# A change to a kernel

A Trainium2 kernel in raw Bass. Each change is traced through the code before it is run; then its result is given, and at the end why.

## The inputs

From the reference program:

~~~python
D_MODEL = 1024
BATCH = 1
SEQ = 512
DEPTH = 2
N_Q_HEADS = 8
N_KV_HEADS = 2
HEAD_DIM = 64
ATTN_WIDTH = N_Q_HEADS * HEAD_DIM
KV_WIDTH = N_KV_HEADS * HEAD_DIM
WINDOW = 128
ATTN_BLOCK = 128
GMLP_GROUPS = 4
GMLP_GROUP_DIM = 128
GMLP_WIDTH = GMLP_GROUPS * GMLP_GROUP_DIM
CHUNK = 128
SPLITS = (ATTN_WIDTH, KV_WIDTH, KV_WIDTH, ATTN_WIDTH,
          GMLP_WIDTH, GMLP_WIDTH, GMLP_WIDTH, D_MODEL, D_MODEL)
IN_WIDTH = sum(SPLITS)
ALPHA = (2 * DEPTH) ** 0.25
BETA = (8 * DEPTH) ** -0.25
LN_EPS = 1e-5
NSA_HEADS = 8
NSA_GROUPS = 2
NSA_HPG = NSA_HEADS // NSA_GROUPS
CMP_LEN = 32
CMP_STRIDE = 16
CMP_HIDDEN = 256
SEL_BLK = 64
N_SEL = 16
WINDOW_2 = 512
DSA_HEADS = 8
DSA_KV_RANK = 128
IDX_HEADS = 8
IDX_DIM = 64
DSA_TOPK = 256
DIFF_HEADS = 8
DIFF_DIM = 64
D_FF = 4 * D_MODEL
NUM_BUCKETS = 32
MAX_DISTANCE = 128
REL_HEADS = NSA_HEADS + DSA_HEADS
QBLK = 128
N_EVEN = (DEPTH + 1) // 2
N_ODD = DEPTH // 2
ALPHA_2 = (2 * DEPTH) ** 0.25
BETA_2 = (8 * DEPTH) ** -0.25
def setup_inputs(seed=0):
    out = dict(first_inputs(seed))
    for name, value in second_inputs(seed + 1).items():
        if name != "x":
            out[name + "_2"] = value
    return out
def setup_inputs(seed=0):
    import zlib
    import numpy as np
    out = dict(_drawn_inputs(seed))
    spreads = {}
    factors = {'b_in': 8.0,
     'attn_sinks': 8.0,
     'gmlp_ln_g': 8.0,
     'gmlp_ln_b': 8.0,
     'w_spatial': 2.811,
     'b_spatial': 8.0,
     'ada_b_2': 3.633,
     'nsa_pe_k_2': 8.0,
     'nsa_w1_k_2': 3.494,
     'nsa_w2_k_2': 3.588,
     'dsa_kv_norm_2': 8.0,
     'diff_subln_2': 8.0}
    for name, (base, spread) in spreads.items():
        noise = np.random.default_rng([zlib.crc32(name.encode()), seed]).standard_normal(out[name].shape)
        drawn = base * np.exp(spread * noise) if base else spread * noise
        out[name] = __import__('jax').numpy.asarray(drawn.astype(out[name].dtype))
    for name, factor in factors.items():
        out[name] = (out[name] * factor).astype(out[name].dtype)
    return out
~~~

## The kernel

This version passes the check below. Parts that the changes do not touch are left out, as marked.

~~~python
from contextlib import ExitStack
import math
import numpy as np
import concourse.bass as bass
from concourse import mybir
ALU = mybir.AluOpType
ACT = mybir.ActivationFunctionType
F32 = mybir.dt.float32
F32R = mybir.dt.float32r
AX_X = mybir.AxisListType.X
P = 128
S = 512
NT = S // P
D = 1024
KT = D // P
DEPTH = 2
HEADS = 8
HD = 64
# ... lines 19 to 28 left out
NCMP = 31
# ... lines 30 to 32 left out
SPLITS = 3
# ... lines 34 to 41 left out
KOFF = (0, 512, 896, 1152)
# ... lines 43 to 57 left out
def shape_constants():
    ident = np.eye(P, dtype=np.float32)
# ... lines 60 to 73 left out
        self.bank, self.full = index % BANKS, index + 1
class Job:
    pass
class Plan:
    def __init__(self):
        self.units, self.order, self.count = {}, [], {"act": 0, "dve": 0, "z": 0}
        self.chunks, self.parts, self.part_of, self.used = [], [], {}, 0
        self.jobs = []
        self.cur = {"z": 0, "p": 0, "s": 0, "m": 0, "r": 0, "pt": 0, "o": 0}
    def unit(self, key, who, n=1):
        self.count[who] += n
        u = Unit(len(self.order), who, self.count[who])
        assert key not in self.units, key
        self.units[key] = u
        self.order.append(u)
        return u
    def load(self, name, free):
        self.chunks.append([name, free])
    def part(self, chunk, key, src=("plain", 0), kt=KT, used=None):
# ... lines 93 to 97 left out
    def dense(self, key, who, chunk, src=("plain", 0), kt=KT):
        self.unit(key, who)
        self.part(chunk, key, src, kt)
    def job(self, kind, h, l=0, m=0):
        j = Job()
        j.kind, j.h, j.l, j.m, j.J = kind, h, l, m, len(self.jobs)
        j.slot = j.J % 4 if kind == "swa" else (j.J - 2 * HEADS) % ZSLOTS
        j.key = (kind, l, h, m)
# ... lines 106 to 112 left out
        j.before = None
# ... lines 114 to 155 left out
        j.ptn = len(whos)
PAIRS = (0, 4, 1, 5, 2, 6, 3, 7)
def make_plan():
    pl = Plan()
# ... lines 160 to 166 left out
    pl.swa = []
# ... lines 168 to 198 left out
        jobs = [pl.job("swa", h, l) for h in PAIRS]
# ... lines 200 to 251 left out
    pl.phase = [len(pl.parts)]
    for kind in range(2):
# ... lines 254 to 260 left out
    jobs = [pl.job(kind, h) for h in PAIRS for kind in ("cmp", "sel", "win")]
    jobs += [pl.job("dsa", h) for h in range(8)]
    pl.even = jobs
# ... lines 264 to 275 left out
    jobs = [pl.job("diff", h, m=m) for h in range(8) for m in range(2)]
    pl.odd = jobs
# ... lines 278 to 287 left out
def steps(pl, jobs):
    n = len(jobs)
    for i, j in enumerate(jobs):
        j.before = None
# ... lines 292 to 295 left out
    for s in range(n + 2):
# ... lines 297 to 299 left out
            pl.t_units(jobs[s])
        if 0 <= s - 2 < n:
# ... lines 302 to 309 stand in the diff
        for t in (2 * c, 2 * c + 1):
            pl.dense(("mo", i, t), "dve", ("mo", i, c), ("plain", t % 2))
def mlp(pl, i):
    for half in range(2):
        for c in range(8 * half, 8 * half + 8):
            pl.load(("m1", i, c), None)
            for t in (2 * c, 2 * c + 1):
# ... lines 317 to 319 left out
        for c in range(4):
            for t in (2 * c, 2 * c + 1):
                pl.unit(("m2", i, half, t), "dve")
# ... lines 323 to 348 left out
class Steps:
    def __init__(self, eng, sem):
        self.eng, self.sem, self.n = eng, sem, 0
    def step(self, ins):
        self.n += 1
        return ins.then_inc(self.sem, 1)
    def settle(self):
        self.eng.wait_ge(self.sem, self.n)
def two_blocks(nc, a, out):
    pl = make_plan()
    u = pl.units
    bias_rows = nc.dram_tensor("bias_rows", (16, P, TW), F32, kind="Internal").ap()
    with ExitStack() as ctx:
        def sb(name, cols):
            return ctx.enter_context(nc.sbuf_tensor(name, [P, cols], F32))
        def sem(name):
            return ctx.enter_context(nc.semaphore(name))
        cols = sb("cols", N_A + N_B + N_C)
# ... lines 367 to 373 stand in the diff
        recips = sb("recips", 4 * ZSLOTS)
        esink = sb("esink", 4 * ZSLOTS)
        sinks = sb("sinks", 2 * HEADS)
        nsinks = sb("nsinks", 2 * HEADS)
        stats = sb("stats", 4 * 6 + 4 * 2 + 4)
        cact = sb("cact", KT)
        ones = sb("ones", 1)
        ccols = sb("ccols", 4 * 32)
        small = sb("small", 8)
        eps = sb("eps", 1)
# ... lines 384 to 395 left out
        lo32, lo_r = at("lo32", HL0, KT * S), at("lo_r", HL0, KT * S, F32R)
# ... lines 397 to 403 left out
        def H(t):
            return tile(lo32, t)
# ... lines 406 to 411 left out
        def M(t):
            return tile(mix, t)
# ... lines 414 to 431 left out
        def A(off, n=S):
            return R(A0 + off, n)
# ... lines 434 to 445 left out
        m8 = A(small0 + 1472, 24)
        e_tmp = small0 + 1504
# ... lines 448 to 455 stand in the diff
        work_at = {1: PT_AT, 2: PT_AT + 256, 3: PT_AT + 640}
        selm_at = {1: 2560, 2: 2816, 3: 3200}
# ... lines 458 to 484 left out
        psum_full = sem("psum_full")
        act_drained = sem("act_drained")
        dve_drained = sem("dve_drained")
# ... lines 488 to 493 left out
        o_drained = sem("o_drained")
# ... lines 495 to 520 left out
        std_ready, var_ready = sem("std_ready"), sem("var_ready")
        lat_done, relu_ready, isc_used = sem("lat_done"), sem("relu_ready"), sem("isc_used")
        future_used, iw_ready, gates_ready = sem("future_used"), sem("iw_ready"), sem("gates_ready")
        mask_in, x_whole = sem("mask_in"), sem("x_whole")
        warm = sem("warm")
# ... lines 526 to 532 stand in the diff
        drained_by = {"act": act_drained, "dve": dve_drained, "z": z_ready}
        def freed(eng, token):
            kind, n = token
            if kind == "unit":
                eng.wait_ge(psum_full, u[n].full)
# ... lines 538 to 541 left out
        def full(eng, key):
            eng.wait_ge(psum_full, u[key].full)
            return psum[:, u[key].bank, :]
        def taken(eng, key):
            eng.wait_ge(drained_by[u[key].who], u[key].drained)
# ... lines 547 to 677 left out
        def _(pe):
            made = [0]
            def begin(key):
                unit = u[key]
                assert unit.index == made[0], (key, unit.index, made[0])
                made[0] += 1
                if unit.index >= BANKS:
                    before = pl.order[unit.index - BANKS]
                    pe.wait_ge(drained_by[before.who], before.drained)
                return psum[:, unit.bank, :]
            part = [0]
            def multiply(o, chunk, op, first=True, last=True):
# ... lines 690 to 694 left out
                hi, lo = (r[:, (q % SPLITS) * PART:(q % SPLITS + 1) * PART] for r in (w_hi, w_lo))
                for k in range(kt):
# ... lines 697 to 699 left out
                    mm = nc.tensor.matmul(o, lo[:, w], op[0](k), start=False, stop=last and k == kt - 1)
                mm.then_inc(psum_full if token[0] == "unit" else part_used, 1)
            def dense(key, chunk, op):
                multiply(begin(key), chunk, op)
            def ada(n):
                o = begin(("ada", n))
                pe.wait_ge(acc_ready, n + 1)
                acc = R(acc_at + (n % 2) * 256, 256)
# ... lines 708 to 719 stand in the diff
                            pe.wait_ge(w_lo_ready, q + j + 1)
                        c = ((q + j) % SPLITS) * PART + k * P
                        hi, lo = w_hi[:, c:c + P], w_lo[:, c:c + P]
                        nc.tensor.matmul(banks[j], hi, op[0](k), start=k == 0, stop=False, skip_group_check=True)
                        nc.tensor.matmul(banks[j], hi, op[1](k), start=False, stop=False, skip_group_check=True)
                        mm = nc.tensor.matmul(banks[j], lo, op[0](k), start=False, stop=k == KT - 1,
                                              skip_group_check=True)
                        if k == KT - 1:
                            mm.then_inc(psum_full, 1)
            def turn(key, src):
                o = begin(key)
                for tt in range(NT):
                    mm = nc.tensor.transpose(o[:, tt * P:(tt + 1) * P], src[:, tt * P:(tt + 1) * P], ident[:, :])
                mm.then_inc(psum_full, 1)
            def scores(j):
# ... lines 735 to 738 left out
                if j.kind == "swa":
                    q, k = R(b1_q + t * S)[hf, :], R(b1_k)[hf, :]
                    for i in range(2):
                        o = begin(("S", j.J, i))
                        c = 0
                        for qb in (2 * i, 2 * i + 1):
                            k0 = max(0, qb - 1) * P
                            n = (qb + 1) * P - k0
                            mm = emit(o, c, q[:, qb * P:(qb + 1) * P], k[:, k0:k0 + n], n)
                            c += n
                        mm.then_inc(psum_full, 1)
                elif j.kind == "cmp":
                    o = begin(("S", j.J, 0))
                    q = A(e_q + t * S)[hf, :]
                    for qb in range(4):
                        mm = emit(o, qb * NCMP, q[:, qb * P:(qb + 1) * P], kcT[hf, :], NCMP)
                    mm.then_inc(psum_full, 1)
                else:
# ... lines 757 to 763 left out
                    for i, qbs in enumerate(((0, 2), (1,), (3,))):
                        o = begin(("S", j.J, i))
                        c = 0
                        for qb in qbs:
                            n = (qb + 1) * P
                            mm = emit(o, c, q[:, qb * P:(qb + 1) * P], k[:, 0:n], n)
                            c += n
                        mm.then_inc(psum_full, 1)
            def transposes(j):
# ... lines 773 to 785 left out
                for i, moves in enumerate(plan):
                    o = begin(("T", j.J, i))
                    for src, dst in moves:
                        n = NCMP if j.kind == "cmp" else P
                        mm = nc.tensor.transpose(o[0:n, dst:dst + P], z[:, src:src + n], ident[:, :])
                    mm.then_inc(psum_full, 1)
            def values(j):
                if not j.has_pt:
                    return
                if j.new_o and j.o >= 2:
                    pe.wait_ge(o_drained, j.o - 1)
# ... lines 797 to 801 left out
                if j.kind == "swa":
                    v = R(b1_v).rearrange("p (b f) -> p b f", b=4)
                    for qb in range(4):
                        mm = nc.tensor.matmul(bank[hf, qb * P:(qb + 1) * P], v[:, qb, hf], pt[:, qb * P:(qb + 1) * P],
                                              start=True, stop=qb == 0)
                        if qb:
                            mm = nc.tensor.matmul(bank[hf, qb * P:(qb + 1) * P], v[:, qb - 1, hf],
                                                  pt[:, 512 + (qb - 1) * P:512 + qb * P], start=False, stop=True)
                elif j.kind == "cmp":
                    mm = nc.tensor.matmul(bank[hf, :], vct[0:NCMP, hf], pt[0:NCMP, 0:512], start=True, stop=False,
                                          skip_group_check=True)
                else:
                    for kb in range(4):
# ... lines 815 to 819 left out
                        elif j.kind == "dsa":
                            v = A(e_ckv).rearrange("p (b f) -> p b f", b=4)[:, kb, :]
                            o, start, stop = bank[:, kb * P:512], kb == 0, kb == 3
                        else:
                            v = A(o_v + j.h * S + kb * P, P)
                            o, start, stop = bank[:, kb * P:512], kb == 0, kb == 3
                        mm = nc.tensor.matmul(o, v, pt[:, KOFF[kb]:KOFF[kb] + n], start=start, stop=stop,
                                              skip_group_check=True)
                mm.then_inc(pv_done, 1)
            def after(j):
                if j.kind == "dsa":
                    pe.wait_ge(o_drained, j.o + 1)
                    pe.wait_ge(uv_in, 16)
                    o = begin(("uv", j.h))
# ... lines 834 to 844 stand in the diff
                for s in range(len(jobs) + 2):
                    if s + AHEAD < len(jobs):
# ... lines 847 to 856 left out
            def first_mean(n):
                pe.wait_ge(sum_ready, 8 * n + 3)
                average(6, M(7), True, True).then_inc(stat_full, 1)
            def early_squares(n):
                pe.wait_ge(sum_ready, 8 * n + 4)
                average(7, M(0), True, False)
                pe.wait_ge(sum_ready, 8 * n + 5)
                average(7, M(2), False, False)
            def last_stats(n):
                pe.wait_ge(sum_ready, 8 * n + 8)
                average(6, M(1), True, False)
                average(7, M(4), False, False)
                pe.wait_ge(ln_centered, 8 * n + 8)
                average(6, X(7), False, True).then_inc(stat_full, 1)
                pe.wait_ge(ln_squared, 8 * n + 7)
# ... lines 872 to 880 stand in the diff
                        first_mean(n)
                    if t == 6:
                        early_squares(n)
                last_stats(n)
            pe.wait_ge(x_in, 80)
            for k in range(KT):
                o = begin(("xT", k))
                for tt in range(NT):
                    mm = nc.tensor.transpose(o[:, tt * P:(tt + 1) * P],
                                             lo32[:, tt * D + k * P:tt * D + (k + 1) * P], ident[:, :])
                mm.then_inc(psum_full, 1)
            pe.wait_ge(memsets, 5)
            pe.wait_ge(vec_in, 16 * N_VEC)
            for i, n in enumerate((N_A, N_B, N_C)):
                o = begin(("vec", i))
                nc.tensor.transpose(o[:, 0:n], mix[0:n, i * P:(i + 1) * P], ident[0:n, 0:n]).then_inc(psum_full, 1)
            pe.wait_ge(tab_in, 32)
            tab, hot = mix[0:BUCKETS + 1, 384:400], mix[0:BUCKETS + 1, 512:512 + TW]
            for i, (c, n) in enumerate(((0, 512), (512, 128))):
                o = begin(("bias", i))
                nc.tensor.matmul(o[0:16, 0:n], tab, hot[:, c:c + n], start=True, stop=True).then_inc(psum_full, 1)
            X_OP, H_OP = operand(hi_r, x_lo), operand(hi_r, lo_r)
            for l in range(DEPTH):
# ... lines 904 to 920 left out
                for g in range(4):
                    mm = nc.tensor.transpose(o[:, g * P:(g + 1) * P], ws_raw[:, g * P:(g + 1) * P], ident[:, :])
                mm.then_inc(psum_full, 1)
                pe.wait_ge(act_drained, u[("vg", l, 3)].drained)
                for tt in range(NT):
                    o = begin(("vgT", l, tt))
                    for t in range(4):
                        mm = nc.tensor.transpose(o[:, t * P:(t + 1) * P], ga(t)[:, tt * P:(tt + 1) * P], ident[:, :])
# ... lines 929 to 942 left out
                for g in range(4):
                    o = begin(("sp", l, g))
                    for c in range(NT):
                        vn = R(b1_vn + c * S)
                        mm = nc.tensor.matmul(o[:, c * P:(c + 1) * P], vn[:, g * P:(g + 1) * P],
# ... lines 948 to 1030 left out
            for h in range(8):
                hf = slice((h % 2) * HD, (h % 2) * HD + HD)
                o = begin(("ql", h))
                nc.tensor.matmul(o, ukT[hf, (h // 2) * P:(h // 2 + 1) * P], A(e_dq + (h // 2) * S)[hf, :],
                                 start=True, stop=True).then_inc(psum_full, 1)
            pe.wait_ge(rp_ready, 8)
            for kind in range(2):
                halves = [begin(("hid", kind, half)) for half in range(2)]
                for kc in range(2):
                    w = arrived(pe, ("w1", kind, kc))
                    for half in range(2):
                        for k in range(KT):
                            c = rp_at + kind * 992 + (8 * kc + k) * 62
                            mm = nc.tensor.matmul(halves[half][:, 0:62], w[:, k, half * P:(half + 1) * P],
                                                  mix[:, c:c + 62], start=kc == 0 and k == 0,
                                                  stop=kc == 1 and k == KT - 1)
                        if kc == 1:
                            mm.then_inc(psum_full, 1)
                    if kc == 0:
                        mm.then_inc(part_used, 1)
            taken(pe, ("hid", 1, 1))
            o = begin("kcT")
            for g in range(2):
                for half in range(2):
                    mm = nc.tensor.matmul(o[g * HD:(g + 1) * HD, 0:NCMP], w2kv[:, half * HD:(half + 1) * HD],
                                          hid[:, half * 62 + g * NCMP:half * 62 + (g + 1) * NCMP],
                                          start=half == 0, stop=half == 1)
            mm.then_inc(psum_full, 1)
            o = begin("vct")
            for g in range(2):
                for half in range(2):
                    mm = nc.tensor.matmul(o[0:NCMP, g * HD:(g + 1) * HD],
# ... lines 1063 to 1065 left out
            mm.then_inc(psum_full, 1)
            taken(pe, "vct")
            taken(pe, "ckvT")
            attention(pl.even)
            last_dense(("mo", 0), 2, H_OP, 3)
            mlp_pe(0, 4)
            dense_pair([("oq", 0), ("oq", 1)], [("oq", 0)] * 2, H_OP, 5)
            for name in ("oq", "ok", "ov"):
                for t in range(2 if name == "oq" else 0, KT):
                    dense((name, t), (name, t // 2), H_OP)
                    if name == "ov" and t:
                        taken(pe, ("ov", t - 1))
                        turn(("ovT", t - 1), A(o_tmp + ((t - 1) % 2) * S))
# ... lines 1079 to 1086 stand in the diff
                    pe.wait_ge(x_ready, k + 1)
                for tt in range(NT):
                    o = begin(("y", tt, c))
                    for k in range(4):
                        mm = nc.tensor.transpose(o[:, k * P:(k + 1) * P], X(4 * c + k)[:, tt * P:(tt + 1) * P], ident[:, :])
                    mm.then_inc(psum_full, 1)
            assert made[0] == len(pl.order) and part[0] == len(pl.parts)
# ... lines 1094 to 1101 left out
        def _(act):
            def sqrt(out_, in_, bias):
                nc.scalar.activation(out_, in_, ACT.Sqrt, bias=bias).then_inc(std_ready, 1)
            def drain(key, dst, func=ACT.Copy, bias=0.0, scale=1.0, m=slice(0, P), n=slice(0, S)):
                o = full(act, key)
                nc.scalar.activation(dst, o[m, n], func, bias=bias, scale=scale).then_inc(act_drained, 1)
            fed = [0]
            def feed(upto, limit):
                while fed[0] < min(upto, limit, len(pl.parts)):
                    q = fed[0]
                    name, src, _, _ = pl.parts[q]
                    view = arrived(act, name)
                    if q >= SPLITS:
                        freed(act, pl.parts[q - SPLITS][3])
                    nc.scalar.activation(part_view(w_hi, q), part_source(view, src), ACT.Copy).then_inc(w_hi_ready, 1)
                    fed[0] += 1
            limit = [pl.phase[0]]
            def pace(key):
                feed(pl.part_of[key] + 1 + SPLITS, limit[0])
            def dense(key, dst, func=ACT.Copy, bias=0.0, scale=1.0):
                pace(key)
                drain(key, dst, func, bias, scale)
            def round_tiles(src, tiles=range(KT), ready=None):
                for t in tiles:
                    if ready:
                        ready(t)
                    nc.scalar.activation(tile(hi_r, t), src(t), ACT.Copy).then_inc(hi_ready, 1)
            act.dma_start(ident[:, :], a["ident"]).then_inc(x_in, 16)
# ... lines 1130 to 1208 left out
            def last_dense(key, n):
                for t in range(6):
                    pace(key + (t,))
                warm_up()
                mean_copy(n)
                squares(n, range(6))
                pace(key + (6,))
                squares(n, (6,))
                pace(key + (7,))
                squares(n, (7,))
                offset_d(n)
# ... lines 1220 to 1294 left out
            for qb in range(1, 4):
                n = (qb + 1) * P
                for j in range(8):
# ... lines 1298 to 1300 left out
                    drain(("I", qb, j), mix[:, c:c + n], ACT.Relu, n=slice(0, n))
# ... lines 1302 to 1307 left out
            act.wait_ge(act_drained, u["vc"].drained)
# ... lines 1309 to 1314 left out
            for v_, k_, tmp, at_v, at_k in (("vs", "ks", e_tmp, e_vs, e_ks), ("vw", "kw", e_tmp + S, e_vw, e_kw)):
                dense(v_, A(tmp))
                dense(k_, A(at_k))
                drain(v_ + "T", A(at_v))
# ... lines 1319 to 1321 left out
            for h in range(8):
                drain(("ql", h), A(e_ql + h * S))
            act.wait_ge(psum_full, u[("ql", 7)].full)
            act.dma_start(w_uv, a["dsa_w_uv_2"][0].rearrange("r h d -> r (h d)")).then_inc(uv_in, 16)
            for kind in range(2):
                for half in range(2):
                    c = (2 * kind + half) * 62
# ... lines 1329 to 1334 stand in the diff
                for s in range(len(jobs) + 2):
                    if s + AHEAD < len(jobs):
                        exps(jobs[s + AHEAD])
                    if s < len(jobs):
                        drain_t(jobs[s])
# ... lines 1340 to 1358 stand in the diff
            def mlp_act(i):
                for half in range(2):
                    for t in range(16 * half, 16 * half + 16):
# ... lines 1362 to 1366 left out
                        drain(("m1", i, t), M(t % 8), ACT.Relu)
                    for t in range(0, 6 if half else 8, 2):
                        last = pl.part_of[("m2", i, half, t + 1)]
                        for q in range(last - 3, last + 1):
                            feed(q + 1 + SPLITS, limit[0])
# ... lines 1372 to 1375 left out
                feed(last + 1, limit[0])
                squares(n, range(3, 6))
                feed(last + 2, limit[0])
                squares(n, (6,))
                feed(last + 3, limit[0])
                squares(n, (7,))
# ... lines 1382 to 1393 stand in the diff
                name = ("oq", "ok", "ov")[i]
                for t in range(KT):
                    if name == "ov" and t >= 2:
                        act.wait_ge(psum_full, u[("ovT", t - 2)].full)
                    dst = A(at_ + t * S) if name != "ov" else A(o_tmp + (t % 2) * S)
                    dense((name, t), dst, scale=-HD ** -0.5 if i == 0 else 1.0)
# ... lines 1400 to 1409 stand in the diff
                c = vec_b(3, "ln_b", t)
                nc.scalar.activation(X(t), X(t), ACT.Identity, bias=cols[:, c:c + 1]).then_inc(x_ready, 1)
            for tt in range(NT):
                drain(("y", tt, 1), hi32[:, tt * D + S:(tt + 1) * D])
        @block.vector
        def _(dve):
            own = Steps(dve, dve_own)
            v = nc.vector
            stds = [0]
            def drain(key, dst, m=slice(0, P), n=slice(0, S)):
                o = full(dve, key)
                v.tensor_copy(dst, o[m, n]).then_inc(dve_drained, 1)
            def ada_sum(n):
                w = arrived(dve, ("ada", n))
                if n >= 2:
                    dve.wait_ge(psum_full, u[("ada", n - 2)].full)
                acc = R(acc_at + (n % 2) * 256, 256)
                own.step(v.tensor_scalar(acc, w[:, 0, :], cact[:, 0:1], None, ALU.mult))
                for k in range(1, KT):
                    own.settle()
                    ins = v.scalar_tensor_tensor(acc, w[:, k, :], cact[:, k:k + 1], acc, ALU.mult, ALU.add)
# ... lines 1431 to 1434 left out
            def ada_drain(n):
                o = full(dve, ("ada", n))
                b = N_A + 2 * n
                v.tensor_tensor(adac[:, 2 * n:2 * n + 2], o[:, 0:2], cols[:, b:b + 2], ALU.add).then_inc(dve_drained, 1)
# ... lines 1439 to 1444 left out
            limit = [pl.phase[0]]
            def feed(upto):
                while fed[0] < min(upto, limit[0], len(pl.parts)):
                    q = fed[0]
                    name, src, _, _ = pl.parts[q]
                    i, _ = arrival[name]
                    view = slot_view(i, pieces(name)[0])
                    dve.wait_ge(w_hi_ready, q + 1)
                    v.tensor_tensor(part_view(w_lo, q), part_source(view, src), part_view(w_hi, q).bitcast(F32),
                                    ALU.subtract).then_inc(w_lo_ready, 1)
                    fed[0] += 1
            def pace(key):
                feed(pl.part_of[key] + 1 + SPLITS)
            def rest_tiles(i, src, dst, tiles=range(KT)):
                for t in tiles:
                    dve.wait_ge(hi_ready, 8 * i + t + 1)
                    v.tensor_tensor(tile(dst, t), src(t), HI(t), ALU.subtract).then_inc(op_ready, 1)
# ... lines 1462 to 1466 left out
            def biased(j):
# ... lines 1468 to 1471 left out
                if j.kind == "cmp":
# ... lines 1473 to 1475 left out
                    bias = biasc.rearrange("p (h b n) -> p h b n", b=4, h=8)[:, j.h, :, :]
# ... lines 1477 to 1504 left out
                for i, qbs in enumerate(((0, 2), (1,), (3,))):
                    o = full(dve, ("S", j.J, i))
                    c = 0
                    for qb in qbs:
                        n, at = (qb + 1) * P, ZOFF[qb]
                        zz, bias = z[:, at:at + n], table[:, S - n:S]
# ... lines 1511 to 1519 left out
            def normalise(j):
# ... lines 1521 to 1553 left out
                for qb, c, n in spans:
                    zz, rr = z[:, c:c + n], stat4(recips, j, qb)
                    if j.kind == "diff" and j.m:
                        z0 = zbuf(pl.jobs[j.J - 1])[:, c:c + n]
                        v.scalar_tensor_tensor(zz, zz, rr, z0, ALU.mult, ALU.add).then_inc(s_ready, 1)
                    else:
                        v.tensor_scalar(zz, zz, rr, None, ALU.mult).then_inc(s_ready, 1)
            def drain_t(j):
# ... lines 1562 to 1565 left out
                drain(("T", j.J, 1), ptbuf(j)[:, 512:896], n=slice(0, 384))
            def outputs(j):
# ... lines 1568 to 1571 left out
                if j.kind == "swa":
                    t = j.h % 4
                    zt = za[:, t * S:(t + 1) * S]
                    v.tensor_tensor(zt, zt, bank, ALU.mult).then_inc(o_drained, 1)
                    dve.wait_ge(o_drained, j.o + 1)
                    both_parts(zt, tile(q_hi, t), tile(za_lo, t)).then_inc(ya_ready, 1)
                elif j.kind == "win":
                    v.tensor_copy(M(j.h % 4), bank).then_inc(o_drained, 1)
                elif j.kind == "dsa":
                    if j.h >= 2:
                        dve.wait_ge(psum_full, u[("uv", j.h - 2)].full)
# ... lines 1583 to 1594 stand in the diff
                    biased(jobs[i])
                    normalise(jobs[i - 1])
                for s in range(len(jobs) + 2):
                    if s + AHEAD < len(jobs):
                        biased(jobs[s + AHEAD])
                    if s + AHEAD - 1 < len(jobs):
                        normalise(jobs[s + AHEAD - 1])
                    if s < len(jobs):
# ... lines 1603 to 1610 stand in the diff
                    v.tensor_tensor(X(t), X(t), stat_row(), ALU.subtract).then_inc(ln_centered, 1)
            def layer_norm(n, operand_at=None):
                dve.wait_ge(d_squared, n + 1)
                dve.wait_ge(stat_full, 3 * n + 3)
                v.tensor_tensor(dev_row(), psum[:, 7, :], M(3), ALU.subtract).then_inc(var_taken, 1)
                dve.wait_ge(d_copied, n + 1)
                for t in (6, 7):
                    own.step(v.tensor_tensor(X(t), X(t), stat_row(), ALU.subtract))
                stds[0] += 1
                dve.wait_ge(std_ready, stds[0])
                own.step(v.reciprocal(dev_row(), dev_row()))
                own.settle()
# ... lines 1623 to 1630 left out
                for t in range(KT + 1):
                    if t < KT:
                        if t < 6:
                            dve.wait_ge(ln_shifted, 6 * n + t + 1)
                        v.scalar_tensor_tensor(dst(t), X(t), gain[:, off + t:off + t + 1], dev_row(),
                                               ALU.mult, ALU.mult).then_inc(ln_scaled, 1)
# ... lines 1637 to 1642 left out
            for k in range(1, KT, 2):
                drain(("xT", k), X(k))
# ... lines 1645 to 1647 left out
            for i, (c, n) in enumerate(((0, N_A), (N_A, N_B), (N_A + N_B, N_C))):
                drain(("vec", i), cols[:, c:c + n], n=slice(0, n))
            dve.wait_ge(const_in, 48)
            v.tensor_scalar(nsinks[:, :], sinks[:, :], -1.0, None, ALU.mult).then_inc(nsink_ready, 1)
# ... lines 1652 to 1854 left out
            def residual(key, n, gate, first, norm=None):
                for t in range(KT):
# ... lines 1857 to 1873 left out
                    v.scalar_tensor_tensor(X(t), o, adac[:, gate + t:gate + t + 1], X(t), ALU.mult, ALU.add)\
                        .then_inc(dve_drained, 1)
# ... lines 1876 to 1907 left out
            residual(("mo", 0), 2, ADA["g1"], True, 2)
            layer_norm(2, (4, lo_r))
            mlp_dve(0)
            dve.wait_ge(ada_ready, 4)
            for name in ("oq", "ok", "ov"):
                for t in range(KT):
                    pace((name, t))
                    if name == "ov" and t:
                        drain(("ovT", t - 1), A(o_v + (t - 1) * S))
            drain(("ovT", 7), A(o_v + 7 * S))
            dve.wait_ge(lam_sem, 16)
            for i in range(2):
                v.tensor_tensor_reduce(out=lam_tmp[:, i * HD:(i + 1) * HD],
# ... lines 1921 to 1926 stand in the diff
            dve.wait_ge(lam_ready, 1)
            own.step(v.tensor_tensor(small[:, 6:7], lamc[:, 3:4], lamc[:, 2:3], ALU.subtract))
            own.settle()
            own.step(v.tensor_scalar(small[:, 6:7], small[:, 6:7], -LAMBDA_INIT, None, ALU.add))
# ... lines 1931 to 1940 stand in the diff
            for tt in range(NT):
                drain(("y", tt, 0), hi32[:, tt * D:tt * D + S])
        @block.gpsimd
        def _(pool):
            g = nc.gpsimd
            def norm_sums(n, key):
# ... lines 1947 to 1950 left out
                for t in range(4):
                    taken(pool, key + (t,))
# ... lines 1953 to 1967 left out
            def prescale(n):
                c = 32 * (n - 1) + 16
                for t in range(KT):
                    pool.wait_ge(ln_scaled, 8 * n + t + 1)
                    g.tensor_tensor(X(t), X(t), dev_row(), ALU.mult).then_inc(x_normed, 1)
                for t in range(KT):
                    pool.wait_ge(x_normed, 8 * (n - 1) + t + 1)
                    g.tensor_scalar(X(t), X(t), ccols[:, c + t:c + t + 1], ccols[:, c + 8 + t:c + 9 + t],
                                    ALU.mult, ALU.add).then_inc(res_scaled, 1)
            def column_products(n):
# ... lines 1978 to 1984 left out
                g.tensor_tensor(ccols[:, c:c + 8], gain, scale, ALU.mult).then_inc(ccols_ready, 1)
                g.tensor_tensor(ccols[:, c + 8:c + 16], offset, scale, ALU.mult).then_inc(pool_own, 1)
                pool.wait_ge(pool_own, 8 + n)
                g.tensor_tensor(ccols[:, c + 8:c + 16], ccols[:, c + 8:c + 16], shift, ALU.add).then_inc(ccols_ready, 1)
# ... lines 1989 to 2000 stand in the diff
                    pool.wait_ge(vn_norm, 4 * l + tt + 1)
                    g.tensor_tensor(vn, vn, lng_row, ALU.mult).then_inc(pool_own, 1)
# ... lines 2003 to 2006 left out
                for t in range(4):
                    taken(pool, ("zg", l, t))
                    zg = R(b1_zg + t * S)
                    g.tensor_tensor(zg, zg, ug[:, t * S:(t + 1) * S], ALU.mult).then_inc(uz_ready, 1)
                pool.wait_ge(psum_full, u[("g", l, 15)].full)
                for t in range(KT):
                    g.tensor_tensor(X(t), tile(x_lo, t).bitcast(F32), HI(t), ALU.add).then_inc(x_whole, 1)
                for t in range(KT):
                    c = vec_a(l, "b_out", t)
                    pool.wait_ge(x_whole, 8 * l + t + 1)
                    g.tensor_scalar(X(t), X(t), ALPHA, cols[:, c:c + 1], ALU.mult, ALU.add).then_inc(res_scaled, 1)
                if l == 1:
                    column_products(1)
                    column_products(2)
# ... lines 2021 to 2027 stand in the diff
                    n, c = (8 * (qb + 1)) - 1, S - (qb + 1) * P + 31
                    at_ = (tables[ti] * 4 + qb) * NCMP
                    g.tensor_copy(biasc[:, at_:at_ + n], tbuf(ti)[:, c:c + 16 * (n - 1) + 1:16]).then_inc(bc_ready, 1)
            norm_sums(2, ("mo", 0))
# ... lines 2032 to 2036 left out
            pool.wait_ge(psum_full, u[("oq", 0)].full)
            pool.dma_start(lam_in, bcast(a["diff_lam_2"], 256)).then_inc(lam_sem, 16)
            norm_sums(4, ("mo", 1))
# ... lines 2040 to 2060 left out
~~~

## The check

Each version is built for the chip and then run in the instruction-level simulator with its race detector on. The run must end, and the outputs must be finite and agree with the reference within bounds. A version can fail by a data race, a semaphore race, a deadlock, NaN or inf, wrong values, a read of memory that it has not written, or a refusal by the build. The simulator fills memory that was never written with NaN and refuses most reads of bytes that still belong to an earlier tile. The race detector takes semaphore waits and drains, with what follows from them, as order. Queue order serves between TensorE's matmuls and transposes, except in the row-tile case below; on another engine it does not order a compute instruction's write after an earlier compute instruction's read, whatever the distance. It also counts as data races, when nothing orders them, two engines on one PSUM bank and 32-partition quadrant, reads included; two matmuls from different row tiles of one tiling mode into one bank and quadrant; and two Pool instructions in which different Q7 cores both read or both write the same 16 partitions, the cores being counted from each operand's start partition. A wait on an engine's compute instruction covers its earlier compute instructions. Most reads of SBUF or PSUM bytes last written under another tensor's name are refused, padding included.

## Change 1, to the kernel above

~~~diff
--- before.py
+++ after.py
@@ -302,8 +302,18 @@
             j = jobs[s - 2]
             if j.kind == "dsa":
                 pl.unit(("uv", j.h), "act")
-            if j.kind == "diff" and j.m:
-                pl.unit(("ms", j.h), "dve")
+            if (j.kind, j.h, j.m) == ("diff", 5, 1):
+                pl.unit("msA", "act")
+            if (j.kind, j.h) == ("diff", 6) and j.m:
+                for h in range(3):
+                    pl.unit(("rb", h), "dve")
+            if (j.kind, j.h, j.m) == ("diff", 7, 0):
+                for h in range(3, 6):
+                    pl.unit(("rb", h), "dve")
+    if jobs[0].kind == "diff":
+        pl.unit("msB", "act")
+        pl.unit(("rb", 6), "dve")
+        pl.unit(("rb", 7), "dve")
 def mixer_out(pl, i):
     for c in range(4):
         pl.load(("mo", i, c), None)
@@ -367,7 +377,7 @@
         adac = sb("adac", 2 * 48)
         ident = sb("ident", P)
         mean_w = sb("mean_w", P)
-        head_w = sb("head_w", P)
+        head_w = sb("head_w", 15)
         tril = sb("tril", P)
         negm = sb("negm", 4 * ZSLOTS)
         sums = sb("sums", 4 * ZSLOTS)
@@ -448,8 +458,10 @@
         e_olat, w_uv = 2048, A(3072, S)
         uk_raw, future = A(1040, 512), A(1552, P)
         rp_at, relu_at = 2048, 2048
-        o_q, o_k, o_v, o_sq = 0, 4096, 8192, 12288
+        o_q, o_k, o_v, o_sel = 0, 4096, 8192, 12288
         o_tmp = 13312
+        sel = A(o_sel, 8 * P)[0:HEADS, :]
+        head_rms = [A(o_tmp + i * S)[0:HEADS, :] for i in range(2)]
         lam_in = A(14336, 256)
         lam_tmp = A(14592, 128)
         lamc = small[:, 0:4]
@@ -526,7 +538,7 @@
         ya_ready, ccols_ready = sem("ya_ready"), sem("ccols_ready")
         selm_ready, rp_ready = sem("selm_ready"), sem("rp_ready")
         hidden_ready = sem("hidden_ready")
-        sq_ready, o_normed = sem("sq_ready"), sem("o_normed")
+        sq_ready, rms_ready, sel_ready = sem("sq_ready"), sem("rms_ready"), sem("sel_ready")
         lam_ready, lam_dots = sem("lam_ready"), sem("lam_dots")
         y_out = sem("y_out")
         dve_own, pool_own = sem("dve_own"), sem("pool_own")
@@ -708,12 +720,14 @@
                 for t in range(2):
                     mm = nc.tensor.matmul(o[:, t:t + 1], acc[:, t * P:(t + 1) * P], ones[:, :], start=True, stop=True)
                 mm.then_inc(psum_full, 1)
-            def dense_pair(keys, chunks, op, i):
+            def dense_pair(keys, chunks, op, i, between=None):
                 banks = [begin(key) for key in keys]
                 q = part[0]
                 part[0] += 2
                 assert [pl.parts[q + j][0] for j in range(2)] == chunks
                 for k in range(KT):
+                    if k == 6 and between:
+                        between()
                     pe.wait_ge(op_ready, 8 * i + k + 1)
                     for j in range(2):
                         if k == 0:
@@ -834,11 +848,27 @@
                     hf = (j.h % 2) * HD
                     nc.tensor.matmul(o[hf:hf + HD, :], w_uv[:, j.h * HD:(j.h + 1) * HD], A(e_olat + (j.h % 2) * S),
                                      start=True, stop=True).then_inc(psum_full, 1)
-                if j.kind == "diff" and j.m:
-                    pe.wait_ge(sq_ready, j.h + 1)
-                    o = begin(("ms", j.h))
-                    nc.tensor.matmul(o, head_w[:, :], A(o_sq + (j.h % 2) * S), start=True, stop=True)\
-                        .then_inc(psum_full, 1)
+                if (j.kind, j.h, j.m) == ("diff", 5, 1):
+                    mean_squares("msA", range(6))
+                if (j.kind, j.h, j.m) == ("diff", 6, 1):
+                    for h in range(3):
+                        spread(h)
+                if (j.kind, j.h, j.m) == ("diff", 7, 0):
+                    for h in range(3, 6):
+                        spread(h)
+            def mean_squares(key, heads):
+                o = begin(key)
+                for h in heads:
+                    pe.wait_ge(sq_ready, h + 1)
+                    mm = nc.tensor.matmul(o[0:HEADS, :], head_w[:, 7 - h:15 - h], H(h), start=h == heads[0],
+                                          stop=h == heads[-1])
+                mm.then_inc(psum_full, 1)
+            def spread(h, o=None):
+                if o is None:
+                    o = begin(("rb", h))
+                pe.wait_ge(rms_ready, 2 if h >= 6 else 1)
+                nc.tensor.matmul(o, sel[:, h * P:(h + 1) * P], head_rms[h >= 6], start=True, stop=True)\
+                    .then_inc(psum_full, 1)
             def attention(jobs):
                 for j in jobs[:AHEAD]:
                     scores(j)
@@ -872,9 +902,9 @@
                 average(7, M(6), False, False)
                 pe.wait_ge(ln_squared, 8 * n + 8)
                 average(7, M(7), False, True).then_inc(stat_full, 1)
-            def last_dense(key, n, op, i=None):
+            def last_dense(key, n, op, i=None, between=None):
                 if i is not None:
-                    dense_pair([key + (0,), key + (1,)], [key + (0,)] * 2, op, i)
+                    dense_pair([key + (0,), key + (1,)], [key + (0,)] * 2, op, i, between)
                 for t in range(0 if i is None else 2, KT):
                     dense(key + (t,), key + (t // 2,), op)
                     if t == 5:
@@ -1079,8 +1109,15 @@
             taken(pe, ("ov", 7))
             turn(("ovT", 7), A(o_tmp + S))
             taken(pe, ("ovT", 7))
+            pe.wait_ge(memsets, 6)
+            pe.wait_ge(sel_ready, 1)
             attention(pl.odd)
-            last_dense(("mo", 1), 4, H_OP, 6)
+            mean_squares("msB", (6, 7))
+            last_banks = [begin(("rb", h)) for h in (6, 7)]
+            def last_heads():
+                spread(6, last_banks[0])
+                spread(7, last_banks[1])
+            last_dense(("mo", 1), 4, H_OP, 6, last_heads)
             mlp_pe(1, 7)
             for c in range(2):
                 for k in range(4 * c, 4 * c + 4):
@@ -1329,6 +1366,18 @@
                     drain(("hid", kind, half), hid[:, c:c + 62], ACT.Gelu_apprx_tanh, n=slice(0, 62))
             drain("kcT", kcT, n=slice(0, NCMP))
             drain("vct", vct[0:NCMP, :], m=slice(0, NCMP), n=slice(0, P))
+            def root(key, i):
+                o = full(act, key)
+                nc.scalar.activation(head_rms[i], o[0:HEADS, :], ACT.Sqrt, bias=eps[0:HEADS, :])\
+                    .then_inc(act_drained, 1)
+            def closing(i, last_job):
+                act.wait_ge(psum_full, u[("T", last_job.J, last_job.ptn - 1)].full)
+                limit[0] = pl.phase[1] if i == 0 else len(pl.parts)
+                feed(pl.phase[i] + SPLITS, limit[0])
+                if i == 0:
+                    for t in range(4):
+                        act.wait_ge(o_drained, pl.even[6 * t + 5].o + 1)
+                    round_tiles(M, range(4))
             def attention(jobs):
                 for j in jobs[:AHEAD]:
                     exps(j)
@@ -1340,19 +1389,26 @@
                     if 0 <= s - 1 < len(jobs) and jobs[s - 1].kind == "diff" and jobs[s - 1].m:
                         h = jobs[s - 1].h
                         act.wait_ge(o_drained, jobs[s - 1].o + 1)
-                        if h >= 2:
-                            act.wait_ge(psum_full, u[("ms", h - 2)].full)
-                        nc.scalar.activation(A(o_sq + (h % 2) * S), M(h), ACT.Square).then_inc(sq_ready, 1)
+                        nc.scalar.activation(H(h), M(h), ACT.Square).then_inc(sq_ready, 1)
                     if 0 <= s - 2 < len(jobs) and jobs[s - 2].kind == "dsa":
                         h = jobs[s - 2].h
                         m = slice((h % 2) * HD, (h % 2) * HD + HD)
                         drain(("uv", h), M(4 + h // 2)[m, :], m=m)
+                    if s == 14 and jobs[s].kind == "diff":
+                        root("msA", 0)
+                    if s == len(jobs) - 1:
+                        closing(int(jobs[s].kind == "diff"), jobs[s])
             attention(pl.even)
-            def mixed(i, key, ready):
-                act.wait_ge(psum_full, u[key].full)
-                limit[0] = pl.phase[1] if i == 0 else len(pl.parts)
-                feed(pl.phase[i] + SPLITS, limit[0])
-                round_tiles(M, ready=ready)
+            def mixed(i):
+                if i == 0:
+                    taken(act, ("uv", 7))
+                    round_tiles(M, range(4, KT))
+                else:
+                    for t in range(KT):
+                        if t == 2:
+                            root("msB", 1)
+                        taken(act, ("rb", t))
+                        round_tiles(M, (t,))
                 last_dense(("mo", i), 2 + 2 * i)
                 deviation(2 + 2 * i)
                 offset_tiles(2 + 2 * i)
@@ -1382,12 +1438,7 @@
                 offset_d(n)
                 feed(last + 4, limit[0])
                 deviation(n)
-            def even_ready(t):
-                if t < 4:
-                    act.wait_ge(o_drained, pl.even[6 * t + 5].o + 1)
-                elif t % 2 == 0:
-                    taken(act, ("uv", 7))
-            mixed(0, ("uv", 7), even_ready)
+            mixed(0)
             mlp_act(0)
             offset_tiles(3)
             for i, at_ in ((0, o_q), (1, o_k), (2, o_v)):
@@ -1400,10 +1451,7 @@
             act.wait_ge(lam_dots, 2)
             nc.scalar.activation(lamc[:, 2:4], lamc[:, 0:2], ACT.Exp).then_inc(lam_ready, 1)
             attention(pl.odd)
-            for h in range(HEADS):
-                taken(act, ("ms", h))
-                sqrt(H(h), H(h), eps[:, :])
-            mixed(1, ("ms", 7), lambda t: act.wait_ge(o_normed, t + 1))
+            mixed(1)
             mlp_act(1)
             for t in range(KT):
                 act.wait_ge(ln_scaled, 8 * 5 + t + 1)
@@ -1583,12 +1631,12 @@
                     v.tensor_copy(A(e_olat + (j.h % 2) * S), bank).then_inc(o_drained, 1)
                 else:
                     v.tensor_copy(M(j.h), bank).then_inc(o_drained, 1)
+            def invert(key, i):
+                taken(dve, key)
+                v.reciprocal(head_rms[i], head_rms[i]).then_inc(rms_ready, 1)
             def head_norm(h):
-                stds[0] += 1
-                dve.wait_ge(std_ready, stds[0])
-                own.step(v.reciprocal(H(h), H(h)))
-                own.settle()
-                v.scalar_tensor_tensor(M(h), M(h), small[:, 7:8], H(h), ALU.mult, ALU.mult).then_inc(o_normed, 1)
+                o = full(dve, ("rb", h))
+                v.scalar_tensor_tensor(M(h), M(h), small[:, 7:8], o, ALU.mult, ALU.mult).then_inc(dve_drained, 1)
             def attention(jobs):
                 biased(jobs[0])
                 for i in range(1, AHEAD):
@@ -1603,8 +1651,12 @@
                         drain_t(jobs[s])
                     if 0 <= s - 1 < len(jobs):
                         outputs(jobs[s - 1])
-                    if 0 <= s - 2 < len(jobs) and jobs[s - 2].kind == "diff" and jobs[s - 2].m:
-                        drain(("ms", jobs[s - 2].h), H(jobs[s - 2].h))
+                    if jobs[0].kind == "diff":
+                        if s == 14:
+                            invert("msA", 0)
+                        if s in (15, 16):
+                            for h in range(3 * (s - 15), 3 * (s - 15) + 3):
+                                head_norm(h)
             def centre(n, tiles):
                 dve.wait_ge(mean_copied, n + 1)
                 for t in tiles:
@@ -1921,6 +1973,8 @@
                                        in0=lam_in[:, 2 * i * HD:(2 * i + 1) * HD],
                                        in1=lam_in[:, (2 * i + 1) * HD:(2 * i + 2) * HD], scale=1.0, scalar=0.0,
                                        op0=ALU.mult, op1=ALU.add, accum_out=lamc[:, i:i + 1]).then_inc(lam_dots, 1)
+            v.tensor_copy(sel.rearrange("p (h m) -> p h m", h=HEADS),
+                          ident[0:HEADS, 0:HEADS].unsqueeze(2).to_broadcast([HEADS, HEADS, P])).then_inc(sel_ready, 1)
             c = vec_b(0, "subln")
             own.step(v.tensor_scalar(small[:, 7:8], cols[:, c:c + 1], 1.0 - LAMBDA_INIT, None, ALU.mult))
             own.settle()
@@ -1931,10 +1985,13 @@
             own.settle()
             dve.wait_ge(x_normed, 24)
             attention(pl.odd)
-            for h in range(HEADS):
-                head_norm(h)
             after_attention(1)
-            rest_tiles(6, M, lo_r)
+            rest_tiles(6, M, lo_r, range(2))
+            invert("msB", 1)
+            rest_tiles(6, M, lo_r, range(2, 6))
+            head_norm(6)
+            head_norm(7)
+            rest_tiles(6, M, lo_r, range(6, 8))
             residual(("mo", 1), 4, 48 + ADA["g1"], True, 4)
             layer_norm(4, (7, lo_r))
             mlp_dve(1)
@@ -1989,12 +2046,13 @@
                 g.tensor_scalar(ccols[:, c + 16:c + 24], gain, ALPHA, None, ALU.mult).then_inc(ccols_ready, 1)
                 g.tensor_scalar(ccols[:, c + 24:c + 32], offset, ALPHA, None, ALU.mult).then_inc(ccols_ready, 1)
             g.memset(mean_w[:, :], 1.0 / D).then_inc(memsets, 1)
-            g.memset(head_w[:, :], 1.0 / P).then_inc(memsets, 1)
+            g.memset(head_w[:, :], 0.0).then_inc(memsets, 1)
             g.memset(eps[:, :], EPS).then_inc(memsets, 1)
             g.memset(ones[:, :], 1.0).then_inc(memsets, 1)
             pool.wait_ge(memsets, 4)
             g.memset(mix[BUCKETS:BUCKETS + 1, 384:400], -MASKED).then_inc(memsets, 1)
             pool.wait_ge(memsets, 5)
+            g.memset(head_w[:, 7:8], 1.0 / P).then_inc(memsets, 1)
             for l in range(DEPTH):
                 for tt in range(NT):
                     vn = R(b1_vn + tt * S)
@@ -2021,7 +2079,7 @@
                 norm_sums(l, ("out", l))
             prescale(1)
             g.memset(biasc, MASKED).then_inc(memsets, 1)
-            pool.wait_ge(memsets, 6)
+            pool.wait_ge(memsets, 7)
             for ti in range(HEADS):
                 pool.wait_ge(t_in[ti % 3], 16 * (ti // 3 + 1))
                 for qb in range(NT):
~~~

### Trace

1. The diff, hunk by hunk.
 - Plan: eight `("ms",h)` units go. "msA" (act) comes after job (5,1), rb0-2 after (6,1), rb3-5 after (7,0), and msB, rb6, rb7 after the loop.
 - `head_w` shrinks from 128 to 15 columns. `sel` is at A 12288 (8x1024) and `head_rms` at A 13312 and 13824.
 - Semaphores: `o_normed` goes; `rms_ready` and `sel_ready` come.
 - PE: `dense_pair` gains `between` at k == 6. `mean_squares`, `spread` and waits on `memsets` 6 and `sel_ready` 1 are added.
 - ACT: `root` and `closing` are added, squares go to `H(h)`, and `mixed` is reordered.
 - DVE: `invert` is added, `head_norm` reads PSUM, and the tail is interleaved.
 - Pool: a seventh memset is added and the biasc wait becomes 7.

2. Plan order against PE order. The diff jobs are index 2h+m, 16 in all. (5,1) is 11, so msA is planned at s=13. (6,1) is 13, so rb0-2 fall at s=15. (7,0) is 14, so rb3-5 fall at s=16. PE's `after(j)` mirrors the same three tests. After the loop PE begins msB, then rb6 and rb7, then the mo pair, matching the plan, so the `made[0]` assertion holds.

3. Is the drain count of msA right? It is planned at s=13 after T(13). ACT runs `root("msA", 0)` at s=14, after `drain_t(jobs[14])`. If T(14) had an act unit, the two would swap and `taken(dve,"msA")` would pass early. Job 14 has m=0. `normalise` folds z0 into the m=1 tile, and `values` returns under `if not j.has_pt`, which indicates that m=0 jobs have no transposes; the defining line is left out. S units count under "z". The order on ACT is therefore T(13), msA, T(15), as planned.

4. DVE counts. s=15: `drain_t(15)`, then head_norm 0-2; the plan has T(15), then rb0-2. s=16: rb3-5. Tail: head_norm 6 and 7 precede the mo residual, as planned. Each count matches.

5. Semaphore trip for msA. ACT squares h=5 at s=12 (job 11), giving `sq_ready` 6. PE waits for 1..6 at s=13. ACT roots at s=14, and DVE `invert` waits on `act_drained`, then gives `rms_ready` 1. PE's spread at s=15 waits for 1. DVE at s=14 needs at most `values(13)`, which precedes PE's s=15 `after`. No cycle arises.

6. Bank reuse. `BANKS` is not printed; banks 6 and 7 serve statistics, so take 6. The order is msA, T15 x3, rb0, rb1, rb2, rb3-5, msB, rb6, rb7, mo0, mo1. rb2 waits for msA (drained s=14), rb3-5 for T15, msB for rb0, rb6 for rb1, rb7 for rb2, mo0 for rb3, mo1 for rb4. All are drained by s=16 without needing later PE work. With 8 banks the waits are looser.

7. Tail, could it lock? ACT: taken rb0, round M0; rb1, round M1 (`hi_ready` 50); `root("msB",1)`. msB needs `sq_ready` 8, set at ACT s=16. DVE: rest 0-1, invert msB (`rms_ready` 2), rest 2-5 (`op_ready` 54). PE: k=0..5 wait for 49..54, then `between` spreads 6 and 7 with `rms_ready` 2. DVE head_norm 6 and 7 follow, ACT rounds M6 and M7, DVE rest 6-7 gives 55 and 56, and PE finishes. `psum_full` rises for msB, rb6, rb7 before mo0 and mo1, because the pair increments only at k=7.

8. Values. `head_w` is zero except column 7. The slice 7-h..15-h puts that column at position h, so row h is the mean over 128 partitions. The width needed is 15 at h=0 and the start is 0 at h=7. Rows of absent heads are 0, so root gives sqrt(eps) and the reciprocal is finite; no NaN multiplies the zeros of `sel`. `sel[p,h,m] = ident[p,h]` spreads row h to 128 partitions. All 8 rows by 512 columns of `head_rms` are written before the spread.

9. Accumulation bits. Each `mean_squares` group starts with `start=True` and owns its bank. The spreads inside the mo pair use other banks, so no open group loses its bits (the Trainium skill's PSUM page describes the clear as per bank and quadrant). Every new matmul starts at partition 0.

10. `H(h)` hazards. ACT writes `lo32` tiles from s=2. The last earlier reads are the ov matmuls, and ACT drained ov after `psum_full`. DVE overwrites tiles 0-5 as `lo_r` after `full` on rb0-5, which follow msA; tiles 6 and 7 after rb6 and rb7, which follow msB. The matmul reads `lo32` under the name that ACT wrote.

11. `M(h)` hazards. DVE's in-place head_norm follows rb full, which follows the mean-square matmul, which follows ACT's square, which followed `o_drained`. Both RAW and WAR are covered. ACT's rounding waits for `taken(act, ("rb", t))`.

12. `sel` and `head_rms` placement. `sel` spans 12288..13312; `head_rms` starts at 13312 and ends at 14336, where `lam_in` begins. The ov temporaries there are read by ovT turns before PE's `taken(pe, ("ovT", 7))`, and odd scores come later. PE waits `sel_ready` 1 before the first spread. The stationary and moving operands are 8 partitions of SBUF; `head_norm` has one PSUM tensor input, which VectorE may take.

13. Memset counts. mean_w 1, head_w 2, eps 3, ones 4, mix 5, head_w column 6 after waiting for 5, biasc 7. PE's wait for 6 covers the column; Pool's 7 covers biasc. Waits for 5 elsewhere keep their meaning. A hidden wait for 6 on biasc cannot be excluded.

14. Removed waits. `std_ready` loses eight increments on ACT and `stds[0]` loses eight on DVE, so later layer norms stay aligned. `o_normed` and `("ms",h)` vanish together.

15. `closing`: is feeding w_hi too early? It now follows only the last T, not uv7 or ms7. If w_hi shares bytes with the z buffers, the last T is their last read; if with pt, `values` would still read. The placement lines are left out, but `PT_AT` appears as an `R` offset. `freed` still guards parts q-3, used before the attention. In even, M0-3 wait for `o_drained` of the win jobs, and the hi tiles keep the order 0-3, 4-7.

16. Weighing. Counts, banks, values and order all close. The riskiest access is the early w_hi write, resting on `act.wait_ge(psum_full, u[("T", last_job.J, last_job.ptn - 1)].full)` and on an unseen layout. Next is msA's drain count, closed by job 14 having no transposes. The forecast is a pass.

Verdict before the run: it passes the check (chance of passing: 80 in 100).

### Result

The version passed the check.

## Why change 1 passed

A near version deadlocked:

~~~text
DeadlockException: Deadlock detected!
simulate(): machine quiescent with 36 timeline(s) still parked — deadlock:
  core 0 I-12796: parked on SemWait { wait: SyncWait { sync_type: semaphore, id: 102, ant_name: Some("dve_drained"), wait_mode: sem_ge_imm, wait_value: Some(224), wait_reg: None }, receive_overhead_ns: 8 }
  core 0 I-17338: parked on SemWait { wait: SyncWait { sync_type: semaphore, id: 100, ant_name: Some("psum_full"), wait_mode: sem_ge_imm, wait_value: Some(673), wait_reg: None }, receive_overhead_ns: 7 }
[cut]
~~~

From that version to this one:

~~~diff
--- before.py
+++ after.py
@@ -313,4 +313,6 @@
     if jobs[0].kind == "diff":
         pl.unit("msB", "act")
+        pl.unit(("rb", 6), "dve")
+        pl.unit(("rb", 7), "dve")
 def mixer_out(pl, i):
     for c in range(4):
@@ -318,7 +320,4 @@
         for t in (2 * c, 2 * c + 1):
             pl.dense(("mo", i, t), "dve", ("mo", i, c), ("plain", t % 2))
-            if i and t == 1:
-                pl.unit(("rb", 6), "dve")
-                pl.unit(("rb", 7), "dve")
 def mlp(pl, i):
     for half in range(2):
@@ -865,6 +864,7 @@
                                           stop=h == heads[-1])
                 mm.then_inc(psum_full, 1)
-            def spread(h):
-                o = begin(("rb", h))
+            def spread(h, o=None):
+                if o is None:
+                    o = begin(("rb", h))
                 pe.wait_ge(rms_ready, 2 if h >= 6 else 1)
                 nc.tensor.matmul(o, sel[:, h * P:(h + 1) * P], head_rms[h >= 6], start=True, stop=True)\
@@ -1114,7 +1114,8 @@
             attention(pl.odd)
             mean_squares("msB", (6, 7))
+            last_banks = [begin(("rb", h)) for h in (6, 7)]
             def last_heads():
-                spread(6)
-                spread(7)
+                spread(6, last_banks[0])
+                spread(7, last_banks[1])
             last_dense(("mo", 1), 4, H_OP, 6, last_heads)
             mlp_pe(1, 7)
~~~

The place where this could most easily have broken is the order of rb6 and rb7 against the mo pair. `dense_pair` increments `psum_full` for both mo banks only at `k == KT - 1`, while `between` runs at k == 6, so the two spreads complete first.

Here the plan puts msB, rb6 and rb7 before the mo units, and `last_banks = [begin(("rb", h)) for h in (6, 7)]` claims them in that order. If msB has full count F, rb6 needs F+1 and rb7 F+2, which the spreads supply.

In the near version the plan is msB, mo0, mo1, rb6, rb7. `head_norm(6)` then waits for F+3, but the two spreads reach only F+2. The mo increments need k = 6 and 7, hence `op_ready` 55 and 56 from `rest_tiles(6, M, lo_r, range(6, 8))`, which DVE issues after `head_norm`.

The parked waits on `psum_full` and `dve_drained` fit this. The first is likely DVE's wait for rb6, the second ACT's `taken(act, ("rb", t))`; the message names neither engine nor unit. The deciding rule comes from the code: one counter serves all units, so plan order must equal completion order.

The trace in hindsight. Step 7 decided it: `psum_full` rises for msB, rb6 and rb7 before mo0 and mo1, and rb6 and rb7 need nothing from k = 6 or 7. Step 2 supplies the matching plan order. Step 3 rests on the left-out `has_pt` line, step 6 on an assumed `BANKS` of 6 and three T units per job, step 13 on unseen waits, and step 15 on the unprinted placement of w_hi. The pass settles these for the checker on this version; a chip was not run.

To carry over. When work is inserted inside an interleaved matmul group whose semaphore increments come at the end, check that the planned unit numbers follow the order of the increments, and that no wait between them needs the group's own completion.
